# Two-layer trunk: differential attention, retention and pooling mixer, convolution-gated MLP

A Trainium2 kernel in Tile, and a series of changes to it. Each change is traced through the code, then its result is given.

Each of two layers projects 512 tokens into queries, keys, values, retention inputs and gates, mixes them, projects back, and runs a gated MLP with a short convolution. Weights stream from HBM through three `raw` buffers, and ScalarE and VectorE split them into F32R high and low halves, so that three matmuls stand for one fp32 product. Attention, retention and pooling run as generators that `serve` and `until` resume between the projection's matmuls at the positions in `PLACE`. `in_order` chains every TensorE instruction in code order, while the other engines follow tracked dependences and slot waits. Apart from the warm-up tile `idle`, which nothing reads, PSUM results are emptied by ScalarE or VectorE before their bank is used again.

## The inputs

The reference program's inputs, by name, type and shape:

~~~text
x: float32 [1, 512, 1024]
norm_mix_pre: float32 [2, 1024]
norm_mix_post: float32 [2, 1024]
w_in: float32 [2, 1024, 2560]
lambda_q1: float32 [2, 64]
lambda_k1: float32 [2, 64]
lambda_q2: float32 [2, 64]
lambda_k2: float32 [2, 64]
diff_subln: float32 [2, 128]
ret_norm: float32 [2, 256]
pool_w: float32 [2, 4, 64, 64]
pool_scale: float32 [2, 256]
w_out: float32 [2, 1024, 1024]
norm_mlp_pre: float32 [2, 1024]
norm_mlp_post: float32 [2, 1024]
w_up: float32 [2, 1024, 5632]
conv_w: float32 [2, 3, 5632]
conv_b: float32 [2, 5632]
w_down: float32 [2, 2816, 1024]
~~~

## The kernel

This version passes the check below.

~~~python
import math
from collections import deque
from contextlib import ExitStack
import numpy as np
import concourse.bass as bass
import concourse.tile as tile
from concourse import mybir
from concourse._compat import with_exitstack
F32 = mybir.dt.float32
F32R = mybir.dt.float32r
I32 = mybir.dt.int32
AF = mybir.ActivationFunctionType
ALU = mybir.AluOpType
AX = mybir.AxisListType
PSUM = bass.MemoryType.PSUM
ORDER = mybir.DependencyInfo(mybir.DependencyClass.NoSync, mybir.DependencyReason.SCHED_ONLY)
P = 128
D = 1024
S = 512
DEPTH = 2
NT = S // P
KC = D // P
DFF = 2816
NFF = DFF // P
NG = NFF // 2
HD = 4
EPS = 1e-6
RSQRT_MAGIC = float(0x5F3759DF - (1 << 23) - (1 << 31))
ROOT = 2.0 ** -14
NEG = -1.0e30
NW = 6
FILL = 2
PER_LAYER = 2256
WARM = 10
NRAW = 3
PLACE = {
    "Q": [98, 118, 140, 161],
    "K": [171, 186, 202, 220],
    "q": [89, 103, 114, 151],
    "k": [162, 181, 208, 220],
    "a": [
        [[152, 202], [208, 214], [221, 225], [191, 214]],
        [[240, 240], [250, 224], [262, 241], [270, 272]],
        [[283, 265], [301, 299], [313, 311], [306, 327]],
        [[310, 328], [351, 337], [374, 375], [385, 381]],
    ],
    "b": [[234, 235, 232, 242], [275, 278, 280, 287], [326, 334, 338, 320], [381, 385, 388, 418]],
    "c": [[241, 236, 242, 243], [282, 260, 284, 296], [330, 342, 326, 350], [386, 402, 397, 427]],
    "e": [264, 317, 373, 452],
    "rows": 404,
    "r1": [395, 431, 465, 513],
    "r2": [425, 439, 479, 523],
    "r3": [427, 445, 497, 531],
    "r4": [491, 500, 545, 553],
    "p": [536, 558],
    "h": [617, 653, 706, 727],
    "X": [24, 46, -85, -49],
}
def place(kind, *at):
    v = PLACE[kind]
    for i in at:
        v = v[i]
    return v
_CONST_PARTS = [
    ("ident", 128), ("mask", 128), ("decay", 512), ("xi", 128), ("zeta", 4), ("bm", 4),
    ("cosa", 32), ("sina", 32), ("cosr", 64), ("sinr", 64), ("cd", 1), ("winv", 2), ("fix", 32),
]
_CONST_AT = {}
_n = 0
for _k, _w in _CONST_PARTS:
    _CONST_AT[_k] = (_n, _n + _w)
    _n += _w
NCONST = _n
STRETCH = 64
up_to_lines = lambda n: -(-n // STRETCH) * STRETCH
_PAR_PARTS = [("gmix", 8), ("gmlp", 8), ("subln", 1), ("retn", 2), ("pools", 2), ("conv", 44 * 4), ("pw", 256)]
_PAR_AT = {}
_n = 0
for _k, _w in _PAR_PARTS:
    _PAR_AT[_k] = (_n, _n + _w)
    _n += _w
NPAR = _n
def _constants():
    c = np.zeros((P, NCONST), np.float32)
    def put(name, a):
        lo, hi = _CONST_AT[name]
        c[:, lo:hi] = np.asarray(a, np.float64).reshape(P, hi - lo).astype(np.float32)
    idx = np.arange(P)
    put("ident", np.eye(P))
    put("mask", np.where(idx[None, :] <= idx[:, None], 0.0, NEG))
    log_g = np.log(1.0 - 2.0 ** (-5.0 - np.arange(4)))
    diff = idx[None, :] - idx[:, None]
    dec = np.where(diff[:, None, :] >= 0, np.exp(np.maximum(diff, 0)[:, None, :] * log_g[None, :, None]), 0.0)
    kscale = 32.0 ** -0.5
    put("decay", dec * kscale)
    hd = idx // 32
    put("xi", np.exp((idx[None, :] + 1.0) * log_g[hd][:, None]))
    put("zeta", np.exp((P - 1.0 - idx[:, None]) * log_g[None, :]) * kscale)
    put("bm", (hd[:, None] == np.arange(4)[None, :]) * 1.0)
    put("cd", np.exp(P * log_g[hd])[:, None])
    pos = np.arange(S, dtype=np.float32)
    for name, rot, theta in (("a", 16, 500000.0), ("r", 32, 10000.0)):
        inv = np.float32(theta) ** (-np.arange(0, rot, 2, dtype=np.float32) / np.float32(rot))
        ang = (pos[:, None] * inv.astype(np.float32)[None, :]).astype(np.float32).astype(np.float64)
        half = rot // 2
        for f, fn in (("cos", np.cos), ("sin", np.sin)):
            t = fn(ang).reshape(NT, P, half).transpose(1, 0, 2)
            put(f + name, t)
    wins = np.array([[2, 4], [8, 16]])
    w_of = wins[:, idx // 64].T
    put("winv", 1.0 / w_of)
    t16 = np.arange(16)
    put("fix", w_of[:, :, None] / np.minimum(t16[None, None, :] + 1, w_of[:, :, None]))
    return c
@with_exitstack
def tile_trunk(ctx: ExitStack, tc: tile.TileContext, x, xt, win, wout, wup, wdown, gpost, par, lam, const, out):
    nc = tc.nc
    te, ve, se, ge, sy = nc.tensor, nc.vector, nc.scalar, nc.gpsimd, nc.sync
    one = ctx.enter_context(tc.tile_pool(name="one", bufs=1))
    wp = ctx.enter_context(tc.tile_pool(name="wp", bufs=1))
    rp = ctx.enter_context(tc.tile_pool(name="rp", bufs=NRAW))
    t4p = ctx.enter_context(tc.tile_pool(name="t4p", bufs=2))
    t2p = ctx.enter_context(tc.tile_pool(name="t2p", bufs=1))
    sp = ctx.enter_context(tc.tile_pool(name="sp", bufs=12))
    tiny = ctx.enter_context(tc.tile_pool(name="tiny", bufs=1))
    pp = ctx.enter_context(tc.tile_pool(name="pp", bufs=1, space=PSUM))
    uid = [0]
    def nm(s):
        uid[0] += 1
        return f"{s}_{uid[0]}"
    BUFS = {"m": 4, "s": 2, "b": 1, "o": 1}
    def bank(tag, shape=(P, 512)):
        return pp.tile(list(shape), F32, tag=tag, name=nm("ps_" + tag), bufs=BUFS[tag])
    ROLES = {"any": list(range(8)), "p0": [0, 1, 2], "p1": [3, 4], "aT": [5, 6], "on": [7], "g": [2]}
    turn = {r: 0 for r in ROLES}
    def t2(role="any", w=512):
        ring = ROLES[role]
        k = ring[turn[role] % len(ring)]
        turn[role] += 1
        return t2p.tile([P, w], F32, tag=f"t2_{k}", name=nm("t2"), padded_shape=[P, 512])
    def t4():
        return t4p.tile([P, D], F32, tag="t4", name=nm("t4"))
    def small(w):
        return sp.tile([P, w], F32, tag="sm", name=nm("sm"), padded_shape=[P, 16])
    def rot_tmp():
        return one.tile([P, 512], F32, tag="rt", name=nm("rt"))
    one.tile([P, STRETCH // 2], F32, tag="edge", name="edge")
    cst = one.tile([P, up_to_lines(NCONST)], F32, tag="cst", name="cst")
    def C(name):
        lo, hi = _CONST_AT[name]
        return cst[:, lo:hi]
    ident = C("ident")
    xs = one.tile([P, NT, D], F32, tag="xs", name="xs")
    ht = one.tile([P, KC, 2, S], F32R, tag="ht", name="ht")
    hth, htl = ht[:, :, 0, :], ht[:, :, 1, :]
    units = []
    for l in range(DEPTH):
        for s in range(5):
            for j in range(4):
                units.append((win[l, s, j], ("in", l, j)))
        for k in range(KC):
            units.append((wout[l, k], ("out", l, k)))
        for g in range(NG):
            for j in range(4):
                units.append((wup[l, g, j], ("up", l, j)))
        for k in range(NFF):
            units.append((wdown[l, k], ("down", l, k)))
    NU = len(units)
    raws, halves = {}, {}
    state = {"dma": 0, "split": 0, "free": NW, "space": [], "slot": -1}
    params = {}
    LAST3 = {"out": KC - 3, "down": NFF - 3}
    def free_space(tag, n):
        a = one.tile([P, 2 * n, D], F32R, tag=tag, name=nm("space"))
        state["space"] += [(a[:, 2 * i, :], a[:, 2 * i + 1, :]) for i in range(n)]
    def load_params(l, q):
        t = one.tile([P, up_to_lines(NPAR)], F32, tag="par", name=nm("par"))
        few = _PAR_AT["conv"][0]
        q.dma_start(t[:, 0:few], par[l][:, 0:few])
        params[l] = {k: t[:, lo:hi] for k, (lo, hi) in _PAR_AT.items()}
        params[l]["rest"] = (t[:, few:NPAR], par[l][:, few:])
    def derive_params(l):
        pr = params[l]
        sy.dma_start(*pr["rest"])
        lam_init = 0.8 - 0.6 * math.exp(-0.3 * l)
        ws = tiny.tile([P, 8], F32, tag="ws", name=nm("ws"), bufs=2)
        ve.tensor_scalar(ws[:, 0:4], pr["subln"].to_broadcast([P, 4]), (1.0 - lam_init) / ROOT, None, op0=ALU.mult)
        ve.tensor_scalar(ws[:, 4:6], pr["retn"], 0.5 / ROOT, None, op0=ALU.mult)
        ve.tensor_copy(ws[:, 6:8], pr["pools"])
        pr["ws"] = ws
        tmp = rot_tmp()
        lr, lp = tmp[:, 0:256], tmp[:, 256:384]
        sy.dma_start(lr, lam[l:l + 1, :].to_broadcast([P, 256]))
        lv = lr.rearrange("p (a b d) -> p a b d", a=2, b=2)
        ve.tensor_tensor(out=lp.rearrange("p (a d) -> p a d", a=2), in0=lv[:, :, 0, :], in1=lv[:, :, 1, :], op=ALU.mult)
        ls = small(2)
        ve.tensor_reduce(ls, lp.rearrange("p (a d) -> p a d", a=2), axis=AX.X, op=ALU.add)
        le = small(2)
        se.activation(le, ls, AF.Exp)
        nl = tiny.tile([P, 1], F32, tag="nl", name=nm("nl"), bufs=2)
        ve.tensor_tensor(out=nl, in0=le[:, 1:2], in1=le[:, 0:1], op=ALU.subtract)
        ve.tensor_scalar(nl, nl, -lam_init, None, op0=ALU.add)
        pr["nlam"] = nl
    def emit_dma():
        j = state["dma"]
        if j >= NU:
            return
        state["dma"] += 1
        r = rp.tile([P, D], F32, tag="raw", name=nm("raw"))
        sy.dma_start(r, units[j][0])
        raws[j] = r
    def emit_split():
        j = state["split"]
        if j >= NU:
            return False
        kind, l, i = units[j][1]
        if i >= LAST3.get(kind, NFF):
            if not state["space"]:
                return False
            h, lo = state["space"].pop(0)
        else:
            if state["free"] == 0:
                return False
            state["free"] -= 1
            k = state["slot"] = (state["slot"] + 1) % NW
            h, lo = (wp.tile([P, D], F32R, tag=f"w{n}{k}", name=nm("w" + n)) for n in "ab")
        state["split"] += 1
        r = raws.pop(j)
        if kind == "down":
            se.copy(h, r)
            ve.tensor_tensor(out=lo, in0=r, in1=h.bitcast(F32), op=ALU.subtract)
        else:
            pr = params[l]
            if kind == "out":
                cuts = [(h, lo, r, pr["ws"][:, i:i + 1])]
            else:
                g = pr["gmix" if kind == "in" else "gmlp"]
                cuts = [(x[:, 0:512], x[:, 512:D], r[:, c * 512:(c + 1) * 512], g[:, 2 * i + c:2 * i + c + 1]) for c, x in enumerate((h, lo))]
            for a, b, x, sc in cuts:
                se.activation(a, x, AF.Copy, scale=sc)
                ve.scalar_tensor_tensor(b, x, sc, a.bitcast(F32), op0=ALU.mult, op1=ALU.subtract)
        halves[j] = [h, lo] if kind in LAST3 else [(x[:, 0:512], x[:, 512:D]) for x in (h, lo)]
        emit_dma()
        return True
    pending = deque()
    def release(j):
        assert j in halves
        del halves[j]
        kind, l, i = units[j][1]
        if i < LAST3.get(kind, NFF):
            pending.append(2)
    def tick():
        for i in range(len(pending)):
            pending[i] -= 1
        while pending and pending[0] <= 0:
            pending.popleft()
            state["free"] += 1
        emit_split()
    now = [0.0]
    last_pe = [None]
    tasks = []
    done = set()
    def in_order(r):
        if last_pe[0] is not None:
            tc.add_manual_dep(r.ins, last_pe[0].ins.name, ORDER, reason="order of TensorE")
        last_pe[0] = r
    def mm(out, lhsT, rhs, **k):
        in_order(te.matmul(out, lhsT=lhsT, rhs=rhs, **k))
    def tr(out, in_):
        in_order(te.transpose(out, in_, ident))
    def task(gen):
        tasks.append([gen, 0, ()])
        resume(tasks[-1])
    def resume(tk):
        try:
            (l, *name), tk[2] = next(tk[0])
            tk[1] = place(*name) + l * PER_LAYER
        except StopIteration:
            tasks.remove(tk)
    class ahead:
        def __init__(self, n):
            self.n = n
        def __enter__(self):
            tc.cur_priority -= self.n
        def __exit__(self, *a):
            tc.cur_priority += self.n
    def serve(columns=0):
        now[0] += columns / 512
        while True:
            due = [tk for tk in tasks if tk[1] <= now[0] and all(n in done for n in tk[2])]
            if not due:
                return
            with ahead(300):
                resume(min(due, key=lambda tk: tk[1]))
    def until(*names):
        old = now[0]
        while not all(n in done for n in names):
            now[0] = min(tk[1] for tk in tasks if all(n in done for n in tk[2]))
            serve()
        now[0] = old
    def main(fn, u, *needs):
        until(*needs)
        while u not in halves:
            if not emit_split():
                until(units[u][1])
        fn()
        tick()
    def rsqrt(v, n, z=None):
        w = small(2 * n)
        z, t = w[:, 0:n] if z is None else z, w[:, n:2 * n]
        ve.tensor_scalar(z.bitcast(I32), v.bitcast(I32), -0.5, RSQRT_MAGIC, op0=ALU.mult, op1=ALU.add)
        for c in (3.0 / 4, 3.0 / 16, 3.0 / 1024):
            if n == 1:
                ve.tensor_scalar(t, z, z, v, op0=ALU.mult, op1=ALU.mult)
                ve.tensor_scalar(z, t, c, z, op0=ALU.subtract, op1=ALU.mult)
            else:
                ve.tensor_tensor(out=t, in0=z, in1=z, op=ALU.mult)
                ve.tensor_tensor(out=t, in0=t, in1=v, op=ALU.mult)
                ve.scalar_tensor_tensor(z, t, c, z, op0=ALU.subtract, op1=ALU.mult)
        return z
    SQ = ROOT * D ** -0.5
    def row_rsqrt(ss, z=None):
        v = small(1)
        ve.tensor_scalar(v, ss[:, 0:1], EPS * ROOT * ROOT, ss[:, 1:2], op0=ALU.add, op1=ALU.add)
        return rsqrt(v, 1, z)
    def head_rsqrt(ss, n, width):
        v = small(n)
        ve.tensor_scalar(v, ss, 1.0 / width, EPS, op0=ALU.mult, op1=ALU.add)
        return rsqrt(v, n)
    def norm_token(t):
        ss = small(2)
        h = t4()
        cut = [slice(0, 512), slice(512, D)]
        for i, c in enumerate(cut):
            se.activation(h[:, c], xs[:, t, c], AF.Square, scale=SQ, accum_out=ss[:, i:i + 1])
        r = row_rsqrt(ss)
        se.activation(h[:, cut[0]], xs[:, t, cut[0]], AF.Copy, scale=r)
        ve.tensor_scalar(h[:, cut[1]], xs[:, t, cut[1]], r, None, op0=ALU.mult)
        return h
    row = {}
    def row_factors(t):
        ss = small(2)
        for i in range(2):
            scr = t2()
            se.activation(scr, xs[:, t, i * 512:(i + 1) * 512], AF.Square, scale=SQ, accum_out=ss[:, i:i + 1])
        row[t] = tiny.tile([P, 1], F32, tag=f"row{t}", name=nm("row"))
        row_rsqrt(ss, row[t])
    def transpose_token(t, h, tags):
        for half in range(2):
            b = bank(tags[half])
            for c in range(4):
                kc = half * 4 + c
                tr(b[:, c * P:(c + 1) * P], h[:, kc * P:(kc + 1) * P])
            bv = b.rearrange("p (c q) -> p c q", c=4)
            dh = hth[:, half * 4:half * 4 + 4, t * P:(t + 1) * P]
            se.copy(dh, bv)
            ve.tensor_tensor(out=htl[:, half * 4:half * 4 + 4, t * P:(t + 1) * P], in0=bv, in1=dh.bitcast(F32), op=ALU.subtract)
    def finish_token(t, ys, gp):
        ss = small(2)
        yg = [t2(), t2()]
        for h in range(2):
            scr = t2()
            se.activation(scr, ys[h], AF.Square, scale=SQ, accum_out=ss[:, h:h + 1])
        for h in range(2):
            ve.tensor_tensor(out=yg[h], in0=ys[h], in1=gp[:, h * 512:(h + 1) * 512], op=ALU.mult)
        r = row_rsqrt(ss)
        for h in range(2):
            xh = xs[:, t, h * 512:(h + 1) * 512]
            ve.scalar_tensor_tensor(xh, yg[h], r, xh, op0=ALU.mult, op1=ALU.add)
    def load_gain(row):
        g = one.tile([P, D], F32, tag="gain", name=nm("gain"))
        se.dma_start(g, gpost[row:row + 1, :].to_broadcast([P, D]))
        return g
    def mm3(ps, lh, ll, rh, rl, start, stop, **k):
        mm(ps, lhsT=lh, rhs=rh, start=start, stop=False, **k)
        mm(ps, lhsT=lh, rhs=rl, start=False, stop=False, **k)
        mm(ps, lhsT=ll, rhs=rh, start=False, stop=stop, **k)
        serve(3 * rh.shape[1])
    def item_tok(ps, j, t, u, cs=(0, 1)):
        for c in cs:
            wh, wl = halves[u][c]
            kc = 2 * j + c
            sl = slice(t * P, (t + 1) * P)
            mm3(ps, hth[:, kc, sl], htl[:, kc, sl], wh, wl, start=(kc == 0), stop=(kc == KC - 1))
    def item_feat(ps, j, ft, u, a=0, b=S, first=True, **k):
        for c in range(2):
            wh, wl = halves[u][c]
            kc = 2 * j + c
            sl = slice(ft * P, (ft + 1) * P)
            mm3(ps[:, a:b], wh[:, sl], wl[:, sl], hth[:, kc, a:b], htl[:, kc, a:b], start=(kc == 0 and first), stop=(kc == KC - 1), **k)
    CHUNKS = {0: ("c1", range(0, 4)), 1: ("c2", range(4, 6)), 2: ("c3", range(6, 7)), 3: ("c4", range(7, 8))}
    def chunk_tiles(which):
        res = {}
        for w in which:
            tg, ks = CHUNKS[w]
            if w < 2:
                both = res[tg] = one.tile([P, len(ks), 2, S], F32R, tag=tg, name=nm(tg))
                th, tl = both[:, :, 0, :], both[:, :, 1, :]
            else:
                th, tl = (one.tile([P, 1, S], F32R, tag=tg + n, name=nm(tg + n)) for n in "hl")
            for c, k in enumerate(ks):
                res[k] = (th, tl, c)
        return res
    warm = t2()
    ve.memset(warm[:, 0:256], 0.0)
    xparts = {}
    def load_xt(j):
        xparts[j] = t4()
        sy.dma_start(xparts[j], xt[j])
    def split_xt(j):
        r = xparts.pop(j)
        for c in range(2):
            dh = hth[:, 2 * j + c, :]
            se.copy(dh, r[:, c * S:(c + 1) * S])
            ve.tensor_tensor(out=htl[:, 2 * j + c, :], in0=r[:, c * S:(c + 1) * S], in1=dh.bitcast(F32), op=ALU.subtract)
    raws[0] = rp.tile([P, D], F32, tag="raw", name=nm("raw"))
    xparts[0] = t4()
    state["dma"] = 1
    load_params(0, se)
    for c in (slice(0, S), slice(S, D)):
        sy.dma_start(raws[0][:, c], units[0][0][:, c])
        sy.dma_start(xparts[0][:, c], xt[0][:, c])
    se.activation(small(1), warm[:, 0:1], AF.Exp)
    load_xt(1)
    emit_dma()
    emit_dma()
    idle = bank("o")
    wz = warm.bitcast(mybir.dt.bfloat16)
    for _ in range(WARM):
        mm(idle, lhsT=wz[:, 0:P], rhs=wz[:, 0:512], start=True, stop=True)
    def load_x(t):
        sy.dma_start(xs[:, t, :], x[t * P:(t + 1) * P, :])
        done.add((0, "xT", t))
    split_xt(0)
    emit_split()
    load_xt(2)
    load_x(0)
    split_xt(1)
    emit_split()
    load_xt(3)
    sy.dma_start(cst[:, 0:NCONST], const)
    derive_params(0)
    load_x(1)
    split_xt(2)
    emit_split()
    row_factors(0)
    row_factors(1)
    load_x(2)
    split_xt(3)
    emit_split()
    load_x(3)
    unit = [0]
    q_order = (0, 1, 2, 3)
    for l in range(DEPTH):
        pr = params[l]
        u0 = unit[0]
        ks = one.tile([P, 4, 2, S], F32R, tag="U1", name=nm("ks"))
        vv = one.tile([P, NT, 512], F32, tag="U2", name=nm("vv"))
        vr = one.tile([P, NT, 256], F32, tag="U4", name=nm("vr"))
        sg = []
        rtok = [one.tile([P, 2, 256], F32, tag=f"c{3 + f}h", name=nm("rtok")) for f in range(2)]
        pooled = []
        mixc = chunk_tiles([0, 1])
        qh, ql = mixc[0][0:2], [[(mixc["c2"].rearrange("p a b s -> p (a b) s"), 0, 4)], [(one.tile([P, 2, S], F32R, tag="gain", name=nm("ql")), 0, 2)]]
        ql[1] += [(one.tile([P, 1, S], F32R, tag=f"c{3 + f}l", name=nm("ql")), 2 + f, 3 + f) for f in range(2)]
        for m, other in ((0, slice(64, 128)), (1, slice(0, 64))):
            for tl, _, _ in ql[m]:
                ge.memset(tl[other].bitcast(F32), 0.0)
        def rope(src, groups, width, half, cos, sin):
            v = src.rearrange("p (g d) -> p g d", d=width)
            rot = v[:, :, 0:2 * half].rearrange("p g (s e) -> p g s e", s=2)
            n = groups * 2 * half
            shp = [P, groups, 2, half]
            tmp = rot_tmp()
            ct, st = tmp[:, 0:n], tmp[:, 256:256 + n]
            cv = ct.rearrange("p (g s e) -> p g s e", g=groups, s=2)
            sv = st.rearrange("p (g s e) -> p g s e", g=groups, s=2)
            cb = cos.unsqueeze(1).unsqueeze(1).to_broadcast(shp)
            sb = sin.unsqueeze(1).unsqueeze(1).to_broadcast(shp)
            ve.tensor_tensor(out=cv, in0=rot, in1=cb, op=ALU.mult)
            ve.tensor_tensor(out=sv, in0=rot, in1=sb, op=ALU.mult)
            ve.tensor_tensor(out=v[:, :, 0:half], in0=cv[:, :, 0, :], in1=sv[:, :, 1, :], op=ALU.subtract)
            ve.tensor_tensor(out=v[:, :, half:2 * half], in0=cv[:, :, 1, :], in1=sv[:, :, 0, :], op=ALU.add)
        cosa = C("cosa").rearrange("p (t e) -> p t e", t=NT)
        sina = C("sina").rearrange("p (t e) -> p t e", t=NT)
        cosr = C("cosr").rearrange("p (t e) -> p t e", t=NT)
        sinr = C("sinr").rearrange("p (t e) -> p t e", t=NT)
        turned_in = []
        def qk_done(ps, t, split):
            kind, n = ("k", t) if split is k_split else ("q", q_order.index(t))
            if len(turned_in) >= (2 if l else 3):
                until(turned_in[-2 if l else -3])
            turned_in.append((l, kind, t))
            tok = t4()[:, 0:512]
            se.activation(tok, ps, AF.Copy, scale=row[t])
            rope(tok, 8, 64, 8, cosa[:, t, :], sina[:, t, :])
            def turned():
                yield (l, kind if l else kind.upper(), n), ()
                b = bank("b")
                for h in range(4):
                    tr(b[:, h * P:(h + 1) * P], tok[:, h * P:(h + 1) * P])
                split(b.rearrange("p (h q) -> p h q", h=4), slice(t * P, (t + 1) * P))
                done.add((l, kind, t))
            task(turned())
        LO, HI = slice(0, 64), slice(64, 128)
        def q_split(bv, sl):
            for m, r in ((0, LO), (1, HI)):
                se.activation(qh[m][r, :, sl], bv[r], AF.Copy, scale=0.125)
            for m, r in ((0, LO), (1, HI)):
                for tl, a, b in ql[m]:
                    ve.scalar_tensor_tensor(tl[r, :, sl], bv[r, a:b], 0.125, qh[m][r, a:b, sl].bitcast(F32), op0=ALU.mult, op1=ALU.subtract)
            for m, r, o in ((0, LO, HI), (1, HI, LO)):
                se.copy(qh[m][o, :, sl], qh[m][r, :, sl])
        def k_split(bv, sl):
            for m, r, o in ((0, LO, HI), (1, HI, LO)):
                se.copy(ks[r, :, m, sl], bv[r])
                ve.tensor_tensor(out=ks[o, :, m, sl], in0=bv[r], in1=ks[r, :, m, sl].bitcast(F32), op=ALU.subtract)
        def v_done(ps, t):
            se.activation(vv[:, t, :], ps, AF.Copy, scale=row[t])
            done.add((l, "v", t))
        def r_done(ps, t):
            tok = rtok[t // 2][:, t % 2, :]
            se.activation(tok, ps[:, 0:256], AF.Copy, scale=row[t])
            pv = ps[:, 256:512].rearrange("p (h d) -> p h d", h=4)
            mu = small(4)
            ve.tensor_reduce(mu, pv, axis=AX.X, op=ALU.add)
            ve.tensor_scalar(mu, mu, row[t], 1.0 / 64, op0=ALU.mult, op1=ALU.mult)
            ve.scalar_tensor_tensor(vr[:, t, :].rearrange("p (h d) -> p h d", h=4), pv, row[t], mu.unsqueeze(2).to_broadcast([P, 4, 64]),
                                    op0=ALU.mult, op1=ALU.subtract)
            rope(tok, 8, 32, 16, cosr[:, t, :], sinr[:, t, :])
            done.add((l, "r", t))
            if t == NT - 1:
                task(row_line())
        rows = []
        def row_line():
            yield (l, "rows"), ()
            b = bank("b")
            for t in range(NT):
                tr(b[:, t * P:(t + 1) * P], row[t].to_broadcast([P, P]))
            rows.append(rot_tmp())
            se.copy(rows[0], b)
            done.add((l, "rows"))
        def gu_done(ps, ft):
            until((l, "rows"), (l, "a", 4 * NT - 1))
            if not sg:
                sg.append(one.tile([P, 2, S], F32, tag="gain", name=nm("sg")))
                pooled.extend(one.tile([P, S], F32, tag=f"c{3 + f}l", name=nm("pooled")) for f in range(2))
            if ft < 2:
                u, g = t2("g"), sg[0][:, ft, :]
                ve.tensor_tensor(out=u, in0=ps, in1=rows[0], op=ALU.mult)
                se.activation(g, u, AF.Tanh, scale=0.5)
                ve.scalar_tensor_tensor(g, g, 1.0, u, op0=ALU.add, op1=ALU.mult)
                done.add((l, "g", ft))
            else:
                ve.tensor_tensor(out=pooled[ft - 2], in0=ps, in1=rows[0], op=ALU.mult)
                task(pool(ft - 2))
        pa, aT_of, o_of, den = {}, {}, {}, {}
        def unit_a(h, i, m):
            n = (i + 1) * P
            if h == 0 and m == 0:
                den[i] = tiny.tile([P, 4, 2], F32, tag="den", name=nm("den"), bufs=3)
            sums, top = den[i][:, h, :], small(1)
            sb = bank("s")
            w, sl = max(n, 256), slice(i * P, (i + 1) * P)
            low = next(tl[:, h - a, sl] for tl, a, b in ql[m] if a <= h < b)
            mm(sb[:, 0:w], lhsT=qh[m][:, h, sl], rhs=ks[:, h, m, 0:w], start=True, stop=False)
            mm(sb[:, 0:w], lhsT=low, rhs=ks[:, h, m, 0:w], start=False, stop=True)
            ve.tensor_tensor(out=sb[:, n - P:n], in0=sb[:, n - P:n], in1=C("mask"), op=ALU.add)
            ve.tensor_reduce(top, sb[:, 0:n], axis=AX.X, op=ALU.max, negate=True)
            p = t2(f"p{m}")
            se.activation(p[:, 0:n], sb[:, 0:n], AF.Exp, bias=top, accum_out=sums[:, m:m + 1])
            if m == 0:
                pa[h, i] = p
                return
            rt = small(2)
            ve.reciprocal(rt[:, 0:1], sums[:, 1:2])
            ve.scalar_tensor_tensor(rt[:, 1:2], rt[:, 0:1], pr["nlam"], sums[:, 0:1], op0=ALU.mult, op1=ALU.mult)
            ve.scalar_tensor_tensor(pa[h, i][:, 0:n], p[:, 0:n], rt[:, 1:2], pa[h, i][:, 0:n], op0=ALU.mult, op1=ALU.add)
        def unit_b(h, i):
            n = (i + 1) * P
            a = pa.pop((h, i))
            b = bank("b")
            for k in range(i + 1):
                tr(b[:, k * P:(k + 1) * P], a[:, k * P:(k + 1) * P])
            aT = t2("aT")
            se.copy(aT[:, 0:n], b[:, 0:n])
            aT_of[h, i] = aT
        def unit_c(h, i):
            aT = aT_of.pop((h, i))
            if h == 0:
                o_of[i] = bank("o")
            o = o_of[i]
            for k in range(i + 1):
                mm(o[:, h * P:(h + 1) * P], lhsT=aT[:, k * P:(k + 1) * P], rhs=vv[:, k, h * P:(h + 1) * P],
                          start=(k == 0), stop=(k == i))
            if h == 3:
                v, e, s0 = small(4), small(4), den.pop(i)[:, :, 0]
                ve.scalar_tensor_tensor(e, s0, EPS, s0, op0=ALU.mult, op1=ALU.mult)
                sq = t2("p1")
                for k in range(4):
                    sl = slice(k * P, (k + 1) * P)
                    se.activation(sq[:, sl], o[:, sl], AF.Square, scale=P ** -0.5, accum_out=v[:, k:k + 1])
                ve.tensor_tensor(out=v, in0=v, in1=e, op=ALU.add)
                r = rsqrt(v, 4)
                on = t2("on")
                ve.tensor_tensor(out=on.rearrange("p (h d) -> p h d", h=4), in0=o.rearrange("p (h d) -> p h d", h=4),
                                 in1=r.unsqueeze(2).to_broadcast([P, 4, P]), op=ALU.mult)
                o_of[i] = on
        def to_mix(b, kc0, n, i):
            bv = b[:, 0:n * P].rearrange("p (c q) -> p c q", c=n)
            th, tl, _ = mixc[kc0]
            dh = th[:, 0:n, i * P:(i + 1) * P]
            se.copy(dh, bv)
            ve.tensor_tensor(out=tl[:, 0:n, i * P:(i + 1) * P], in0=bv, in1=dh.bitcast(F32), op=ALU.subtract)
        def unit_e(i):
            on = o_of.pop(i)
            b = bank("b")
            for h in range(4):
                tr(b[:, h * P:(h + 1) * P], on[:, h * P:(h + 1) * P])
            to_mix(b, 0, 4, i)
        ret = {}
        st_bd = [None]
        on_of = {}
        def ret_1(c):
            tok = rtok[c // 2][:, c % 2, :]
            b = bank("b")
            tr(b[:, 0:P], tok[:, 0:P])
            tr(b[:, P:2 * P], tok[:, P:2 * P])
            w = t4()
            qe, kq, kz = w[:, 0:512], w[:, 512:768], w[:, 768:896]
            ge.memset(qe, 0.0)
            zeta = C("zeta").unsqueeze(2).to_broadcast([P, 4, 32])
            ve.tensor_tensor(out=kz.rearrange("p (h d) -> p h d", h=4), in0=tok[:, 128:256].rearrange("p (h d) -> p h d", h=4), in1=zeta, op=ALU.mult)
            for h in range(4):
                sl = slice(32 * h, 32 * h + 32)
                se.copy(qe[sl, h * P:(h + 1) * P], b[sl, 0:P])
            ve.tensor_copy(kq[:, 0:P], b[:, P:2 * P])
            ve.tensor_tensor(out=kq[:, P:2 * P], in0=b[:, 0:P], in1=C("xi"), op=ALU.mult)
            ret[c] = (qe, kq, kz)
        def ret_2(c):
            qe, kq, kz = ret[c]
            b = bank("b")
            mm(b, lhsT=kq[:, 0:P], rhs=qe, start=True, stop=True)
            ve.tensor_tensor(out=qe, in0=b, in1=C("decay"), op=ALU.mult)
        def ret_3(c):
            ind, kq, kz = ret.pop(c)
            b = bank("b")
            if c > 0:
                mm(b[:, 0:256], lhsT=kq[:, P:2 * P], rhs=st_bd[0], start=True, stop=False, skip_group_check=True)
            for h in range(4):
                mm(b[:, 64 * h:64 * h + 64], lhsT=ind[:, h * P:(h + 1) * P], rhs=vr[:, c, 64 * h:64 * h + 64],
                          start=(c == 0), stop=True, skip_group_check=True)
            if c < NT - 1:
                bu = bank("s")
                mm(bu[:, 0:256], lhsT=kz, rhs=vr[:, c, :], start=True, stop=True)
                ns = one.tile([P, 256], F32, tag="state", name=nm("state"), bufs=2)
                bm = C("bm").unsqueeze(2).to_broadcast([P, 4, 64])
                ve.tensor_tensor(out=ns.rearrange("p (h d) -> p h d", h=4), in0=bu[:, 0:256].rearrange("p (h d) -> p h d", h=4), in1=bm, op=ALU.mult)
                if c > 0:
                    ve.scalar_tensor_tensor(ns, st_bd[0], C("cd"), ns, op0=ALU.mult, op1=ALU.add)
                st_bd[0] = ns
            oc = rtok[c // 2][:, c % 2, :]
            ov = oc.rearrange("p (h d) -> p h d", h=4)
            se.copy(oc, b[:, 0:256])
            sq = t2("p1", 256)
            se.activation(sq, oc, AF.Square)
            ss = small(4)
            ve.tensor_reduce(ss, sq.rearrange("p (h d) -> p h d", h=4), axis=AX.X, op=ALU.add)
            r = head_rsqrt(ss, 4, 64)
            ve.tensor_tensor(out=ov, in0=ov, in1=r.unsqueeze(2).to_broadcast([P, 4, 64]), op=ALU.mult)
            on_of[c] = oc
        def ret_4(c):
            oc = on_of.pop(c)
            b = bank("b")
            for f in range(2):
                tr(b[:, f * P:(f + 1) * P], oc[:, f * P:(f + 1) * P])
            tmp = t2("p1", 256)
            tv = tmp.rearrange("p (f q) -> p f q", f=2)
            sl = slice(c * P, (c + 1) * P)
            ve.tensor_tensor(out=tv, in0=b[:, 0:256].rearrange("p (f q) -> p f q", f=2), in1=sg[0][:, :, sl], op=ALU.mult)
            th, tl, _ = mixc[4]
            dh = th[:, :, sl]
            se.copy(dh, tv)
            ve.tensor_tensor(out=tl[:, :, sl], in0=tv, in1=dh.bitcast(F32), op=ALU.subtract)
        def pool_f(f):
            u = pooled[f]
            a, b2 = t2("p0"), t2("p0")
            def window(dst, src, lag, sl=slice(0, P)):
                ve.tensor_copy(dst[sl, 0:lag], src[sl, 0:lag])
                ve.tensor_tensor(out=dst[sl, lag:S], in0=src[sl, lag:S], in1=src[sl, 0:S - lag], op=ALU.add)
            window(a, u, 1)
            if f == 1:
                window(b2, a, 2)
                window(a, b2, 4)
            window(b2, a, 8 if f else 2, slice(64, 128))
            se.copy(b2[0:64, :], a[0:64, :])
            ve.tensor_tensor(out=b2[:, 0:16], in0=b2[:, 0:16], in1=C("fix")[:, 16 * f:16 * f + 16], op=ALU.mult)
            ve.scalar_tensor_tensor(u, b2, C("winv")[:, f:f + 1], u, op0=ALU.mult, op1=ALU.subtract)
        def pool_mm(f):
            b = bank("b")
            mm(b, lhsT=pr["pw"][:, f * P:(f + 1) * P], rhs=pooled[f], start=True, stop=True)
            mixc.update(chunk_tiles([2 + f]))
            dh, dl, _ = mixc[6 + f]
            se.copy(dh[:, 0, :], b)
            ve.tensor_tensor(out=dl[:, 0, :], in0=b, in1=dh[:, 0, :].bitcast(F32), op=ALU.subtract)
        heads = [(h, i) for i in range(NT) for h in range(4)]
        def scores():
            for n, (h, i) in enumerate(heads):
                for m in range(2):
                    yield (l, "a", i, h, m), (*[(l, x, t) for x in "qk" for t in range(max(i, 1) + 1)], *[(l, "b", n - 3)] * (n >= 3 and m == 0))
                    unit_a(h, i, m)
                done.add((l, "a", n))
            free_space("U1", 2)
            done.update((("out", l, 5), ("out", l, 6)))
        def turns():
            for n, (h, i) in enumerate(heads):
                yield (l, "b", i, h), ((l, "a", n), *[(l, "c", n - 2)] * (n >= 2))
                unit_b(h, i)
                done.add((l, "b", n))
        def values():
            for n, (h, i) in enumerate(heads):
                yield (l, "c", i, h), ((l, "b", n), *[(l, "v", t) for t in range(i + 1)], *[(l, "e", i - 1)] * (h == 3 and i > 0))
                unit_c(h, i)
                done.add((l, "c", n))
                if h == 3:
                    done.add((l, "o", i))
            free_space("U2", 1)
            done.add(("out", l, 7))
        def outputs():
            for i in range(NT):
                yield (l, "e", i), ((l, "o", i),)
                unit_e(i)
                done.add((l, "e", i))
        def retention(c):
            yield (l, "r1", c), ((l, "r", c), *[(l, "r3", c - 2)] * (c >= 2), *[(l, "r1", c - 1)] * (c >= 1))
            ret_1(c)
            done.add((l, "r1", c))
            yield (l, "r2", c), ()
            ret_2(c)
            yield (l, "r3", c), [(l, "r3", c - 1)] * (c >= 1)
            ret_3(c)
            done.add((l, "r3", c))
            yield (l, "r4", c), ((l, "g", 0), (l, "g", 1), (l, "a", 4 * c + 3))
            ret_4(c)
            done.add((l, "r4", c))
        def pool(f):
            pool_f(f)
            yield (l, "p", f), ()
            pool_mm(f)
            done.add((l, "p", f))
        dones = [lambda ps, t: qk_done(ps, t, q_split), lambda ps, t: qk_done(ps, t, k_split), v_done, r_done, gu_done]
        banks = {}
        def in_item(s, j, t, rel, *cs):
            if (s, t) not in banks:
                banks[s, t] = bank("m")
            u = u0 + 4 * s + j
            (item_feat if s == 4 else item_tok)(banks[s, t], j, t, u, *cs)
            if rel:
                release(u)
            if j == 3:
                with ahead(300):
                    dones[s](banks.pop((s, t)), t)
        for s in range(5):
            od = q_order if s == 0 else range(NT)
            plan = [(j, t) for ts in (od[0:2], od[2:4]) for j in range(4) for t in ts]
            if s == 0 and l:
                plan = [(j, t) for t in od for j in range(4)]
            elif s == 0:
                plan = [(0, t, (c,)) for c in range(2) for t in od] + [(1, t) for t in od] + [(j, t) for t in od for j in (2, 3)]
            for n, (j, t, *cs) in enumerate(plan):
                if t not in row and j == 2:
                    row_factors(t)
                main(lambda: in_item(s, j, t, all(x[0] != j for x in plan[n + 1:]), *cs), u0 + 4 * s + j,
                     *[(l, "xT", x) for x in ((t,) if s < 4 else range(NT))])
            if s == 1:
                for gen in (turns(), values(), outputs(), scores()):
                    task(gen)
            if s == 3:
                for c in range(NT):
                    task(retention(c))
        unit[0] += 20
        def project(kn, lhs, plan, tags, u0, gain, needs, then, hook=None):
            ys = {}
            gp = None
            def item(k, t, cols, rel):
                if t not in ys:
                    ys[t] = [bank(tg) for tg in tags[t]]
                lh, ll = lhs(k, t)
                wh, wl = halves[u0 + k]
                for a, w, first in ((lh, wh, True), (lh, wl, False), (ll, wh, False)):
                    for h in cols:
                        mm(ys[t][h], lhsT=a, rhs=w[:, h * 512:(h + 1) * 512],
                           start=(k == 0 and first), stop=(k == kn - 1 and w is wh and a is ll))
                    serve(512 * len(cols))
                if rel:
                    release(u0 + k)
            for n, (k, t, *cols) in enumerate(plan):
                if hook is not None:
                    hook(k)
                if k == kn - 1 and gp is None:
                    gp = gain()
                main(lambda: item(k, t, cols or (0, 1), all(x[0] != k for x in plan[n + 1:])), u0 + k, *needs(k, t))
                if k == kn - 1 and cols != [0]:
                    with ahead(300):
                        finish_token(t, ys[t], gp)
                        then(t, tags[t])
        def store(t, tags):
            for q, h in ((sy, 0), (se, 512)):
                q.dma_start(out[t * P:(t + 1) * P, h:h + 512], xs[:, t, h:h + 512])
        def next_mlp(t, tags):
            hn = norm_token(t)
            def turned():
                yield (l, "h", t), ()
                transpose_token(t, hn, tags)
                done.add((l, "hT", t))
            task(turned())
        def next_mixer(t, tags, l=l + 1):
            def turned():
                yield (l, "X", t), ()
                transpose_token(t, xs[:, t, :], tags)
                row_factors(t)
                done.add((l, "xT", t))
            task(turned())
        def mix_lhs(k, t):
            a, b, c = mixc[k]
            return a[:, c, t * P:(t + 1) * P], b[:, c, t * P:(t + 1) * P]
        plan = [(k, t) for k in range(KC) for t in (0, 1)] + [(k, t) for t in (2, 3) for k in range(KC)]
        def mixed(k, t):
            if k == 0 and t == 2:
                return (l, "e", NT - 1), (l, "r4", NT - 1), (l, "p", 0), (l, "p", 1)
            return ((l, "e", t) if k < 4 else (l, "r4", t) if k < 6 else (l, "p", k - 6),)
        project(KC, mix_lhs, plan, {0: ("m", "m"), 1: ("m", "m"), 2: ("s", "s"), 3: ("b", "o")},
                unit[0], lambda: load_gain(2 * l), mixed, next_mlp)
        state["space"] = []
        unit[0] += KC
        gain2 = load_gain(2 * l + 1)
        conv = pr["conv"].rearrange("p (f c) -> p f c", c=4)
        later = [one.tile([P, n, S], F32, tag=tg, name=nm("act")) for tg, n in (("U1", 8), ("U2", 4), ("U4", 2))]
        act32_of = {}
        for tl in later:
            for c in range(tl.shape[1]):
                act32_of[KC + len(act32_of)] = tl[:, c, :]
        def act32(k):
            return act32_of[k]
        slots = chunk_tiles(range(4))
        gates = {}
        def conv_f(ps, f):
            acc = t2()
            se.activation(acc, ps, AF.Identity, bias=conv[:, f, 3:4], scale=conv[:, f, 2:3])
            ve.scalar_tensor_tensor(acc[:, 1:S], ps[:, 0:S - 1], conv[:, f, 1:2], acc[:, 1:S], op0=ALU.mult, op1=ALU.add)
            ve.scalar_tensor_tensor(acc[:, 2:S], ps[:, 0:S - 2], conv[:, f, 0:1], acc[:, 2:S], op0=ALU.mult, op1=ALU.add)
            return acc
        def up_done(ps, g, ft):
            if ft < 2:
                acc = conv_f(ps, 2 * g + ft)
                se.activation(acc, acc, AF.Gelu_apprx_tanh)
                gates[2 * g + ft] = acc
            else:
                k = 2 * g + ft - 2
                acc = conv_f(ps, NFF + k)
                gt = gates.pop(k)
                if k < KC:
                    ve.tensor_tensor(out=acc, in0=acc, in1=gt, op=ALU.mult)
                    ah, al, c = slots[k]
                    se.copy(ah[:, c, :], acc)
                    ve.tensor_tensor(out=al[:, c, :], in0=acc, in1=ah[:, c, :].bitcast(F32), op=ALU.subtract)
                else:
                    ve.tensor_tensor(out=act32(k), in0=acc, in1=gt, op=ALU.mult)
        u0 = unit[0]
        bks = {}
        def up_item(g, j, ft, a, b):
            tags = ["m"] * 4 if g % 2 == 0 else ["s", "s", "b", "o"]
            fresh = (g, ft) not in bks
            if fresh:
                bks[g, ft] = bank(tags[ft])
            u = u0 + 4 * g + j
            k = dict(skip_group_check=True) if g == 1 and ft < 2 else {}
            item_feat(bks[g, ft], j, ft, u, a, b, fresh or not k, **k)
            if b == S and ft == 3:
                release(u)
            if b == S and j == 3:
                up_done(bks.pop((g, ft)), g, ft)
        HALF = S // 2
        items = [(0, j, ft, 0, HALF) for j in range(4) for ft in range(4)]
        items += [(1, j, ft, 0, HALF) for j in range(FILL) for ft in range(2)]
        items += [(0, j, ft, HALF, S) for j in range(4) for ft in range(4)]
        items += [(1, j, ft, HALF if j < FILL and ft < 2 else 0, S) for j in range(4) for ft in range(4)]
        items += [(g, j, ft, 0, S) for g in range(2, NG) for j in range(4) for ft in range(4)]
        for it in items:
            need = range(0, 2) if it[4] == HALF and it[0] == 0 else range(0, 3) if it[4] == HALF else range(NT)
            main(lambda: up_item(*it), u0 + 4 * it[0] + it[1], *[(l, "hT", t) for t in need])
        unit[0] += 4 * NG
        if l + 1 < DEPTH:
            load_params(l + 1, se)
            derive_params(l + 1)
        split_at = set()
        def prep_act(k):
            if k in slots or k >= NFF:
                return
            dst = (hth, htl, k - KC) if k < 2 * KC else slots[k - 2 * KC]
            src = act32(k)
            se.copy(dst[0][:, dst[2], :], src)
            ve.tensor_tensor(out=dst[1][:, dst[2], :], in0=src, in1=dst[0][:, dst[2], :].bitcast(F32), op=ALU.subtract)
            slots[k] = dst
        def hook(k):
            if k >= 2 and k not in split_at:
                split_at.add(k)
                prep_act(KC + 2 * (k - 2))
                prep_act(KC + 2 * (k - 2) + 1)
                if k == 9:
                    free_space("U1", 2)
                    free_space("U2", 1)
        def act_lhs(k, t):
            a, b, c = slots[k]
            return a[:, c, t * P:(t + 1) * P], b[:, c, t * P:(t + 1) * P]
        q_order = (2, 3, 0, 1)
        plan = [(k, t) for pair in ((0, 1), (2, 3)) for k in range(2) for t in pair]
        plan += [(k, t) for k in range(2, NFF - 7) for t in range(NT)]
        plan += [(k, t) for t in q_order[:3] for k in range(NFF - 7, NFF)]
        plan += [(k, q_order[3], h) for h in range(2) for k in range(NFF - 7, NFF)]
        project(NFF, act_lhs, plan, {0: ("s", "s"), 1: ("b", "o"), 2: ("m", "m"), 3: ("m", "m")},
                unit[0], lambda: gain2, lambda k, t: (), store if l == DEPTH - 1 else next_mixer, hook)
        state["space"] = []
        unit[0] += NFF
def kernel(**inputs):
    import numpy as _np
    import concourse.bacc as _bacc
    import concourse.tile as _tile
    from concourse import mybir as _mybir
    from concourse.bass_utils import run_bass_kernel_spmd as _run
    a = {k: _np.asarray(v) for k, v in inputs.items()}
    L = DEPTH
    cols = lambda v: v.reshape(L, -1, P).transpose(0, 2, 1)
    conv = _np.concatenate([a["conv_w"], a["conv_b"][:, None, :]], axis=1)
    conv = conv.reshape(L, 4, 2 * NFF, P).transpose(0, 3, 2, 1).reshape(L, P, 8 * NFF)
    pw = _np.zeros((L, P, 256), _np.float32)
    for g in range(4):
        r, f = g % 2, g // 2
        pw[:, 64 * r:64 * r + 64, 128 * f + 64 * r:128 * f + 64 * r + 64] = a["pool_w"][:, g]
    lam = _np.concatenate([a["lambda_q1"], a["lambda_k1"], a["lambda_q2"], a["lambda_k2"]], axis=-1)
    par = _np.concatenate([
        cols(a["norm_mix_pre"]), cols(a["norm_mlp_pre"]), a["diff_subln"][:, :, None],
        cols(a["ret_norm"]), cols(a["pool_scale"]), conv, pw], axis=-1)
    win = a["w_in"].reshape(L, 4, 2, P, 5, 512).transpose(0, 4, 1, 3, 2, 5).reshape(L, 5, 4, P, D)
    wup = a["w_up"].reshape(L, 4, 2, P, 2, NG, 256).transpose(0, 5, 1, 3, 2, 4, 6).reshape(L, NG, 4, P, D)
    gpost = _np.stack([a["norm_mix_post"], a["norm_mlp_post"]], axis=1).reshape(2 * L, D)
    feed = {
        "x": a["x"].reshape(S, D), "xt": a["x"].reshape(S, 4, 2, P).transpose(1, 3, 2, 0).reshape(4, P, D),
        "win": win, "wout": a["w_out"].reshape(L, KC, P, D), "wup": wup, "wdown": a["w_down"].reshape(L, NFF, P, D),
        "gpost": gpost, "par": par, "lam": lam, "cst": _constants(),
    }
    nc = _bacc.Bacc("TRN2", target_bir_lowering=False, num_devices=1)
    arrays, args = {}, []
    for name, v in feed.items():
        v = _np.ascontiguousarray(v)
        arrays[f"in_{name}"] = v
        args.append(nc.dram_tensor(f"in_{name}", v.shape, _mybir.dt.from_np(v.dtype), kind="ExternalInput").ap())
    args.append(nc.dram_tensor("out_0", (S, D), _mybir.dt.float32, kind="ExternalOutput").ap())
    with _tile.TileContext(nc) as tc:
        tile_trunk(tc, *args)
    r = _run(nc, [arrays], core_ids=[0])
    return r.results[0]["out_0"].reshape(1, S, D)
~~~

## The check

Each version is built for the chip and then run in the instruction-level simulator with its race detector on. The run must end, and the outputs must be finite and agree with the reference within bounds. A version can fail by a data race (a PSUM bank conflict among them), a semaphore race, a deadlock, NaN or inf, wrong values, a read of memory that it has not written, or a refusal by the build. The simulator fills memory that was never written with NaN and refuses most reads of bytes that still belong to an earlier tile. Tile gives a tile its slot at its first write; tiles of one tag take their slots in the order in which the code first writes them, while other ready work may be reordered; a deadlock over slots is found when the kernel is built.

## Change 1, to the kernel above

~~~diff
--- before.py
+++ after.py
@@ -128,16 +128,24 @@
     def nm(s):
         uid[0] += 1
         return f"{s}_{uid[0]}"
-    BUFS = {"m": 4, "s": 2, "b": 1, "o": 1}
-    def bank(tag, shape=(P, 512)):
-        return pp.tile(list(shape), F32, tag=tag, name=nm("ps_" + tag), bufs=BUFS[tag])
+    BANKS = {"m": (0, 1, 2), "s": (4, 5), "b": (6, 3), "o": (7,)}
+    took = dict.fromkeys(BANKS, 0)
+    def bank(role, shape=(P, 512)):
+        k = role
+        if role in BANKS:
+            k = BANKS[role][took[role] % len(BANKS[role])]
+            took[role] += 1
+        return pp.tile(list(shape), F32, tag=f"bank{k}", name=nm(f"ps_{role}"), bufs=1)
+    OUT_BANKS = {0: (4, 5), 1: (1, 2), 2: (0, 7), 3: (6, 3)}
+    DOWN_BANKS = {0: (0, 7), 1: (6, 3), 2: (4, 5), 3: (1, 2)}
+    UP_BANKS = ((4, 5, 1, 2), (0, 7, 6, 3))
     ROLES = {"any": list(range(8)), "p0": [0, 1, 2], "p1": [3, 4], "aT": [5, 6], "on": [7], "g": [2]}
     turn = {r: 0 for r in ROLES}
-    def t2(role="any", w=512):
+    def t2(role="any", w=512, dtype=F32):
         ring = ROLES[role]
         k = ring[turn[role] % len(ring)]
         turn[role] += 1
-        return t2p.tile([P, w], F32, tag=f"t2_{k}", name=nm("t2"), padded_shape=[P, 512])
+        return t2p.tile([P, w], dtype, tag=f"t2_{k}", name=nm("t2"), padded_shape=[P, 512])
     def t4():
         return t4p.tile([P, D], F32, tag="t4", name=nm("t4"))
     def small(w):
@@ -627,31 +635,39 @@
             tr(b[:, 0:P], tok[:, 0:P])
             tr(b[:, P:2 * P], tok[:, P:2 * P])
             w = t4()
-            qe, kq, kz = w[:, 0:512], w[:, 512:768], w[:, 768:896]
-            ge.memset(qe, 0.0)
+            ind, qx, kz = w[:, 0:512], w[:, 512:640], w[:, 640:768]
+            qe, ql2, kk = (t2("p0", n, F32R) for n in (512, 512, 256))
+            kh, kl = kk[:, 0:P], kk[:, P:2 * P]
+            for x in (qe, ql2):
+                ge.memset(x.bitcast(F32), 0.0)
             zeta = C("zeta").unsqueeze(2).to_broadcast([P, 4, 32])
             ve.tensor_tensor(out=kz.rearrange("p (h d) -> p h d", h=4), in0=tok[:, 128:256].rearrange("p (h d) -> p h d", h=4), in1=zeta, op=ALU.mult)
             for h in range(4):
                 sl = slice(32 * h, 32 * h + 32)
-                se.copy(qe[sl, h * P:(h + 1) * P], b[sl, 0:P])
-            ve.tensor_copy(kq[:, 0:P], b[:, P:2 * P])
-            ve.tensor_tensor(out=kq[:, P:2 * P], in0=b[:, 0:P], in1=C("xi"), op=ALU.mult)
-            ret[c] = (qe, kq, kz)
+                cut = slice(h * P, (h + 1) * P)
+                se.copy(qe[sl, cut], b[sl, 0:P])
+                ve.tensor_tensor(out=ql2[sl, cut], in0=b[sl, 0:P], in1=qe[sl, cut].bitcast(F32), op=ALU.subtract)
+            se.copy(kh, b[:, P:2 * P])
+            ve.tensor_tensor(out=kl, in0=b[:, P:2 * P], in1=kh.bitcast(F32), op=ALU.subtract)
+            ve.tensor_tensor(out=qx, in0=b[:, 0:P], in1=C("xi"), op=ALU.mult)
+            ret[c] = (qe, ql2, kh, kl, ind, qx, kz)
         def ret_2(c):
-            qe, kq, kz = ret[c]
+            qe, ql2, kh, kl, ind, qx, kz = ret.pop(c)
             b = bank("b")
-            mm(b, lhsT=kq[:, 0:P], rhs=qe, start=True, stop=True)
-            ve.tensor_tensor(out=qe, in0=b, in1=C("decay"), op=ALU.mult)
+            for n, (x, y) in enumerate(((kh, qe), (kh, ql2), (kl, qe))):
+                mm(b, lhsT=x, rhs=y, start=(n == 0), stop=(n == 2))
+            ve.tensor_tensor(out=ind, in0=b, in1=C("decay"), op=ALU.mult)
+            ret[c] = (ind, qx, kz)
         def ret_3(c):
-            ind, kq, kz = ret.pop(c)
+            ind, qx, kz = ret.pop(c)
             b = bank("b")
             if c > 0:
-                mm(b[:, 0:256], lhsT=kq[:, P:2 * P], rhs=st_bd[0], start=True, stop=False, skip_group_check=True)
+                mm(b[:, 0:256], lhsT=qx, rhs=st_bd[0], start=True, stop=False, skip_group_check=True)
             for h in range(4):
                 mm(b[:, 64 * h:64 * h + 64], lhsT=ind[:, h * P:(h + 1) * P], rhs=vr[:, c, 64 * h:64 * h + 64],
                           start=(c == 0), stop=True, skip_group_check=True)
             if c < NT - 1:
-                bu = bank("s")
+                bu = bank("b")
                 mm(bu[:, 0:256], lhsT=kz, rhs=vr[:, c, :], start=True, stop=True)
                 ns = one.tile([P, 256], F32, tag="state", name=nm("state"), bufs=2)
                 bm = C("bm").unsqueeze(2).to_broadcast([P, 4, 64])
@@ -752,7 +768,7 @@
         banks = {}
         def in_item(s, j, t, rel, *cs):
             if (s, t) not in banks:
-                banks[s, t] = bank("m")
+                banks[s, t] = bank("m" if s else ((4, 5, 1, 2) if l else (0, 1, 2, 4))[q_order.index(t)])
             u = u0 + 4 * s + j
             (item_feat if s == 4 else item_tok)(banks[s, t], j, t, u, *cs)
             if rel:
@@ -760,6 +776,7 @@
             if j == 3:
                 with ahead(300):
                     dones[s](banks.pop((s, t)), t)
+        took["m"] = 0
         for s in range(5):
             od = q_order if s == 0 else range(NT)
             plan = [(j, t) for ts in (od[0:2], od[2:4]) for j in range(4) for t in ts]
@@ -829,7 +846,7 @@
             if k == 0 and t == 2:
                 return (l, "e", NT - 1), (l, "r4", NT - 1), (l, "p", 0), (l, "p", 1)
             return ((l, "e", t) if k < 4 else (l, "r4", t) if k < 6 else (l, "p", k - 6),)
-        project(KC, mix_lhs, plan, {0: ("m", "m"), 1: ("m", "m"), 2: ("s", "s"), 3: ("b", "o")},
+        project(KC, mix_lhs, plan, OUT_BANKS,
                 unit[0], lambda: load_gain(2 * l), mixed, next_mlp)
         state["space"] = []
         unit[0] += KC
@@ -869,7 +886,7 @@
         u0 = unit[0]
         bks = {}
         def up_item(g, j, ft, a, b):
-            tags = ["m"] * 4 if g % 2 == 0 else ["s", "s", "b", "o"]
+            tags = UP_BANKS[g % 2]
             fresh = (g, ft) not in bks
             if fresh:
                 bks[g, ft] = bank(tags[ft])
@@ -918,7 +935,7 @@
         plan += [(k, t) for k in range(2, NFF - 7) for t in range(NT)]
         plan += [(k, t) for t in q_order[:3] for k in range(NFF - 7, NFF)]
         plan += [(k, q_order[3], h) for h in range(2) for k in range(NFF - 7, NFF)]
-        project(NFF, act_lhs, plan, {0: ("s", "s"), 1: ("b", "o"), 2: ("m", "m"), 3: ("m", "m")},
+        project(NFF, act_lhs, plan, DOWN_BANKS,
                 unit[0], lambda: gain2, lambda k, t: (), store if l == DEPTH - 1 else next_mixer, hook)
         state["space"] = []
         unit[0] += NFF
~~~

This change gives PSUM tiles fixed single-buffer tags `bank0` to `bank7`, resets `took["m"]` per layer, and computes `ret_2` from F32R halves held in three `t2("p0")` tiles. Two things are to be checked: whether every `p0` slot taken by `ret_1` is freed by work preceding its waiters in TensorE order, and whether each `bank{k}` is evacuated without needing later TensorE work.

`unit_a` takes one `"p0"` tile per head when `m == 0`, on turns 0 to 15 over `t2_0`, `t2_1`, `t2_2`. The last, `pa[3, 3]`, is in `t2_0` (15 % 3), and its last reader is `unit_b(3, 3)`, placed at 418. `ret_1(0)` is placed at 395 and takes turns 16, 17, 18: `qe` in `t2_1`, `ql2` in `t2_2`, `kk` in `t2_0`. The first two belonged to heads 13 and 14, transposed at 385 and 388. The third still belongs to `pa[3, 3]`.

Role `"b"` alternates two banks. From 395 to 418 its takers are `ret_1(0)`, `row_line` at 404 and `unit_b(3, 3)`, so the third needs the first one's bank. That bank is emptied by lines that include `se.copy(kh, b[:, P:2 * P])`, which is also the first write of `kk`.

The copy waits for `t2_0`. `t2_0` waits for the transposes of `unit_b(3, 3)`. Those wait for the bank's single buffer, and the bank waits for the copy. `in_order` holds all later TensorE work behind them, so the slots deadlock.

Verdict: it deadlocks.

Result: the version deadlocked.

~~~text
DeadlockException: Deadlock detected!
Tile par_740_4248 (needed by I-4249, InstDMACopy from kernel.py::187) is waiting for a slot of tag 'par' of pool 'one' (bufs=1); all of that tag's slots are held by par_4_87.
Tile t2_365_1679 (needed by I-1682, InstMemset from kernel.py::642) is waiting for a slot of tag 't2_1' of pool 't2p' (bufs=1); all of that tag's slots are held by t2_338_1533.
Tile wa_379_1755 (needed by I-1757, InstActivation from kernel.py::248) is waiting for a slot of tag 'wa4' of pool 'wp' (bufs=1); all of that tag's slots are held by wa_215_1031.
Tile wa_383_1780 (needed by I-1782, InstActivation from kernel.py::248) is waiting for a slot of tag 'wa5' of pool 'wp' (bufs=1); all of that tag's slots are held by wa_229_1081.
[cut]
~~~

## Change 2, to the kernel above

~~~diff
--- before.py
+++ after.py
@@ -128,9 +128,17 @@
     def nm(s):
         uid[0] += 1
         return f"{s}_{uid[0]}"
-    BUFS = {"m": 4, "s": 2, "b": 1, "o": 1}
-    def bank(tag, shape=(P, 512)):
-        return pp.tile(list(shape), F32, tag=tag, name=nm("ps_" + tag), bufs=BUFS[tag])
+    BANKS = {"m": (0, 1, 2), "s": (4, 5), "b": (6, 3), "o": (7,)}
+    took = dict.fromkeys(BANKS, 0)
+    def bank(role, shape=(P, 512)):
+        k = role
+        if role in BANKS:
+            k = BANKS[role][took[role] % len(BANKS[role])]
+            took[role] += 1
+        return pp.tile(list(shape), F32, tag=f"bank{k}", name=nm(f"ps_{role}"), bufs=1)
+    OUT_BANKS = {0: (4, 5), 1: (1, 2), 2: (0, 7), 3: (6, 3)}
+    DOWN_BANKS = {0: (0, 7), 1: (6, 3), 2: (4, 5), 3: (1, 2)}
+    UP_BANKS = ((4, 5, 1, 2), (0, 7, 6, 3))
     ROLES = {"any": list(range(8)), "p0": [0, 1, 2], "p1": [3, 4], "aT": [5, 6], "on": [7], "g": [2]}
     turn = {r: 0 for r in ROLES}
     def t2(role="any", w=512):
@@ -651,7 +659,7 @@
                 mm(b[:, 64 * h:64 * h + 64], lhsT=ind[:, h * P:(h + 1) * P], rhs=vr[:, c, 64 * h:64 * h + 64],
                           start=(c == 0), stop=True, skip_group_check=True)
             if c < NT - 1:
-                bu = bank("s")
+                bu = bank("b")
                 mm(bu[:, 0:256], lhsT=kz, rhs=vr[:, c, :], start=True, stop=True)
                 ns = one.tile([P, 256], F32, tag="state", name=nm("state"), bufs=2)
                 bm = C("bm").unsqueeze(2).to_broadcast([P, 4, 64])
@@ -752,7 +760,7 @@
         banks = {}
         def in_item(s, j, t, rel, *cs):
             if (s, t) not in banks:
-                banks[s, t] = bank("m")
+                banks[s, t] = bank("m" if s else ((4, 5, 1, 2) if l else (0, 1, 2, 4))[q_order.index(t)])
             u = u0 + 4 * s + j
             (item_feat if s == 4 else item_tok)(banks[s, t], j, t, u, *cs)
             if rel:
@@ -829,7 +837,7 @@
             if k == 0 and t == 2:
                 return (l, "e", NT - 1), (l, "r4", NT - 1), (l, "p", 0), (l, "p", 1)
             return ((l, "e", t) if k < 4 else (l, "r4", t) if k < 6 else (l, "p", k - 6),)
-        project(KC, mix_lhs, plan, {0: ("m", "m"), 1: ("m", "m"), 2: ("s", "s"), 3: ("b", "o")},
+        project(KC, mix_lhs, plan, OUT_BANKS,
                 unit[0], lambda: load_gain(2 * l), mixed, next_mlp)
         state["space"] = []
         unit[0] += KC
@@ -869,7 +877,7 @@
         u0 = unit[0]
         bks = {}
         def up_item(g, j, ft, a, b):
-            tags = ["m"] * 4 if g % 2 == 0 else ["s", "s", "b", "o"]
+            tags = UP_BANKS[g % 2]
             fresh = (g, ft) not in bks
             if fresh:
                 bks[g, ft] = bank(tags[ft])
@@ -918,7 +926,7 @@
         plan += [(k, t) for k in range(2, NFF - 7) for t in range(NT)]
         plan += [(k, t) for t in q_order[:3] for k in range(NFF - 7, NFF)]
         plan += [(k, q_order[3], h) for h in range(2) for k in range(NFF - 7, NFF)]
-        project(NFF, act_lhs, plan, {0: ("s", "s"), 1: ("b", "o"), 2: ("m", "m"), 3: ("m", "m")},
+        project(NFF, act_lhs, plan, DOWN_BANKS,
                 unit[0], lambda: gain2, lambda k, t: (), store if l == DEPTH - 1 else next_mixer, hook)
         state["space"] = []
         unit[0] += NFF
~~~

This change replaces the PSUM tag pools with eight single-buffer tags chosen by role rings or fixed tables, and moves `bu` to role `"b"`. Two things are to be checked: whether the `"m"` ring, whose `took` count carries into the second layer, meets only banks whose holders can be evacuated by then, and whether `OUT_BANKS`, `UP_BANKS` and `DOWN_BANKS` name banks free of unfinished role tiles.

Stages 1 to 4 take 16 `"m"` tiles per layer, so the second layer enters at 16 % 3 = 1: keys 0 to 3 get `bank1`, `bank2`, `bank0`, `bank1`. Banks 1 and 2 hold the third and fourth queries of `(4, 5, 1, 2)`. `bank0` held token 0's transposes, copied to `hth` before query 0 can run. A query bank empties through `se.activation(tok, ps, AF.Copy, scale=row[t])`, which needs the `t4` slot of the tile two earlier; in the second layer `until(turned_in[-2 if l else -3])` has already emitted that tile's transposes. In the first layer it looks back three, but the `"Q"` and `"K"` places put those transposes ahead of the next tile in the same bank, and the fourth query sits in `bank4`, outside the `"b"` ring (6, 3) that they need.

`gu_done` waits for `(l, "a", 4 * NT - 1)`, so banks 4 and 5 have no scores left when token 0's output starts. Banks 1 and 2 hold a gate tile and a pooling tile of `gu_done`, which VectorE empties. Tokens 2 and 3, on (0, 7) and (6, 3), start after `mixed` waits for the last `"e"`, `"r4"` and both `"p"`. `UP_BANKS` alternates two disjoint sets, and down tokens 0 and 1 take the set of `g` = 9. Every wait points backward.

Verdict: it passes the check.

Result: the version passed the check.

## Change 3, to the kernel above

~~~diff
--- before.py
+++ after.py
@@ -402,7 +402,8 @@
                 res[k] = (th, tl, c)
         return res
     warm = t2()
-    ve.memset(warm[:, 0:256], 0.0)
+    ge.memset(warm, 0.0)
+    se.activation(warm[:, 0:1], warm[:, 0:1], AF.Exp)
     xparts = {}
     def load_xt(j):
         xparts[j] = t4()
@@ -416,11 +417,11 @@
     raws[0] = rp.tile([P, D], F32, tag="raw", name=nm("raw"))
     xparts[0] = t4()
     state["dma"] = 1
-    load_params(0, se)
     for c in (slice(0, S), slice(S, D)):
+        sy.dma_start(xparts[0][:, c], xt[0][:, c])
+        if c.start == 0:
+            load_params(0, sy)
         sy.dma_start(raws[0][:, c], units[0][0][:, c])
-        sy.dma_start(xparts[0][:, c], xt[0][:, c])
-    se.activation(small(1), warm[:, 0:1], AF.Exp)
     load_xt(1)
     emit_dma()
     emit_dma()
~~~

This change clears all of `warm` on GpSimd, runs the early `Exp` in place on its first column, and issues the first parameter load from `sy` between reordered startup loads. Two things are to be checked: whether the warm-up matmuls read `warm` only after both writes and leave nothing used in `idle`, and whether `raws[0]`, `xparts[0]` and the `gmix` columns are fully loaded before `split_xt` and `emit_split` read them.

`ge.memset(warm, 0.0)` writes all 512 columns, and the in-place `AF.Exp` rewrites column 0 with a value near 1. The 10 warm-up matmuls read `wz[:, 0:512]` in bf16, which is 1024 bytes, or F32 columns 0 to 255. Both writers stand above them and overlap those bytes, so tracked dependences order both writes first, and the operands are finite. `idle` is the output of these matmuls alone, each with `start=True`. Its `"o"` bank is released behind the tenth, and `unit_c` opens its own group with `start=(k == 0)`.

The loop runs with `c.start` 0 and 512, so two transfers fill all 1024 columns of `xparts[0]` and two fill `raws[0]`. `if c.start == 0:` holds once, giving the single `par` buffer one load of `few` = 21 columns; `gmix` is the first 8. `params[0]` therefore exists before `emit_split` looks it up. The Trainium skill's page "DMA: Bandwidth & Descriptors" says that data has landed once the full semaphore increment arrives. `split_xt(0)` and `emit_split` come later in the code and wait for each transfer they read, so the reordered issue is harmless.

Verdict: it passes the check.

Result: the version passed the check.

## Change 4, on top of change 2

~~~diff
--- before.py
+++ after.py
@@ -768,6 +768,7 @@
             if j == 3:
                 with ahead(300):
                     dones[s](banks.pop((s, t)), t)
+        took["m"] = 0
         for s in range(5):
             od = q_order if s == 0 else range(NT)
             plan = [(j, t) for ts in (od[0:2], od[2:4]) for j in range(4) for t in ts]
~~~

This change sets `took["m"]` to zero at the start of each layer's input projection, so the `"m"` ring begins at `bank0` every time. Two things are to be checked: whether restarting at `bank0` meets a tile whose readers can finish before the new first write, and whether the later `"m"` tiles follow the fixed first-stage banks in `in_item` without a circular wait through `qk_done`.

The new line stands above `for s in range(5):`. In the first layer the count is already 0, because only `idle`, in role `"o"`, has taken a bank by then. In the second layer it replaces 16, so keys 0 to 3 get `bank0`, `bank1`, `bank2`, `bank0`. `bank0` was last written by `transpose_token` for token 0 under `DOWN_BANKS[0]`, (0, 7). `se.copy(dh, bv)` and a VectorE subtraction empty it into `hth` and `htl`. Query 0 waits for `(l, "xT", 0)` and precedes every key, so those transposes are earlier on TensorE and nothing later is needed.

Stage 0 uses banks 4, 5, 1, 2 for tokens 2, 3, 0, 1. Key 1 meets query 0 in `bank1`, key 2 meets query 1 in `bank2`, and key 3 meets key 0 in `bank0`. Each holder empties through the `tok` activation, whose `t4` slot belongs to the tile two earlier. `until(turned_in[-2 if l else -3])` emits that tile's transposes first: query 2 for query 0, query 3 for query 1, query 0 for key 0. All of them precede the waiting key on TensorE, so no circle forms.

Verdict: it passes the check.

Result: the version passed the check.
